# A change to a kernel

A Trainium2 kernel in raw Bass. Each change is traced through the code before it is run; then its result is given, and at the end why.

## The inputs

From the reference program:

~~~python
D_MODEL = 1024
BATCH = 1
SEQ = 512
DEPTH = 1
CHUNK = 64
Q_BLOCK = 128
EPS = 1e-6
H_A = 4
DH_A = 64
W_A = H_A * 2 * DH_A
H_B = 8
DH_B = 64
W_B = H_B * DH_B
H_I = 4
D_I = 64
TOPK_MAX = 256
N_MEM = 256
H_X = 4
DH_X = D_MODEL // H_X
N_GROUPS = 4
EXP_PER_GROUP = 8
N_EXPERTS = N_GROUPS * EXP_PER_GROUP
TOP_K_INNER = 2
D_EXPERT = 512
MOE_BLOCK = 256
IN_WIDTHS = (H_A * 2 * DH_A, H_A * 2 * DH_A, H_A * 2 * DH_A, H_B * DH_B, DH_B, DH_B, H_I * D_I, D_I, H_I)
D_IN = sum(IN_WIDTHS)
IN_SPLITS = tuple(sum(IN_WIDTHS[:i + 1]) for i in range(len(IN_WIDTHS) - 1))
kernel_name = "hybrid_diff_dsa_hiermoe_block"
_drawn_inputs = setup_inputs
def setup_inputs(seed: int = 0) -> dict:
    key = jax.random.key(seed)
    ks = jax.random.split(key, 32)
    def nrm(k, shape, scale):
        return jax.random.normal(k, shape, jnp.float32) * scale
    def gain(k, shape):
        return 1.0 + 0.02 * jax.random.normal(k, shape, jnp.float32)
    L, D = DEPTH, D_MODEL
    return {
        "x": nrm(ks[0], (BATCH, SEQ, D), 1.0),
        "mem": nrm(ks[1], (BATCH, N_MEM, D), 1.0),
        "mix_norm": gain(ks[2], (L, D)),
        "w_in": nrm(ks[3], (L, D, D_IN), D ** -0.5),
        "lam_q1": nrm(ks[4], (L, DH_A), 0.1),
        "lam_k1": nrm(ks[5], (L, DH_A), 0.1),
        "lam_q2": nrm(ks[6], (L, DH_A), 0.1),
        "lam_k2": nrm(ks[7], (L, DH_A), 0.1),
        "diff_subln": gain(ks[8], (L, 2 * DH_A)),
        "w_branch_a": nrm(ks[9], (L, W_A, D), W_A ** -0.5),
        "w_branch_b": nrm(ks[10], (L, W_B, D), W_B ** -0.5),
        "w_gate": nrm(ks[11], (L, D, 2 * D), D ** -0.5),
        "b_gate": nrm(ks[12], (L, 2 * D), 0.02),
        "w_out": nrm(ks[13], (L, D, D), D ** -0.5),
        "cross_norm": gain(ks[14], (L, D)),
        "mem_norm": gain(ks[15], (L, D)),
        "w_cq": nrm(ks[16], (L, D, D), D ** -0.5),
        "w_ckv": nrm(ks[17], (L, D, 2 * D), D ** -0.5),
        "w_co": nrm(ks[18], (L, D, D), D ** -0.5),
        "ffn_norm": gain(ks[19], (L, D)),
        "w_group": nrm(ks[20], (L, D, N_GROUPS), D ** -0.5),
        "b_group": nrm(ks[21], (L, N_GROUPS), 0.01),
        "w_router": nrm(ks[22], (L, D, N_EXPERTS), D ** -0.5),
        "b_router": nrm(ks[23], (L, N_EXPERTS), 0.01),
        "w1": nrm(ks[24], (L, N_EXPERTS, D, D_EXPERT), D ** -0.5),
        "w3": nrm(ks[25], (L, N_EXPERTS, D, D_EXPERT), D ** -0.5),
        "w2": nrm(ks[26], (L, N_EXPERTS, D_EXPERT, D), D_EXPERT ** -0.5),
        "final_norm": gain(ks[27], (D,)),
    }
def setup_inputs(seed=0):
    import zlib
    import numpy as np
    out = dict(_drawn_inputs(seed))
    spreads = {}
    factors = {'lam_q2': 2.759,
     'b_gate': 4.429,
     'cross_norm': 6.169,
     'mem_norm': 8.0,
     'b_group': 56.736,
     'b_router': 33.808,
     'final_norm': 9.706,
     'ffn_norm': 8.0}
    for name, (base, spread) in spreads.items():
        noise = np.random.default_rng([zlib.crc32(name.encode()), seed]).standard_normal(out[name].shape)
        drawn = base * np.exp(spread * noise) if base else spread * noise
        out[name] = __import__('jax').numpy.asarray(drawn.astype(out[name].dtype))
    for name, factor in factors.items():
        out[name] = (out[name] * factor).astype(out[name].dtype)
    return out
~~~

## The kernel

This version passes the check below. Parts that the changes do not touch are left out, as marked.

~~~python
import math
import concourse.bass as bass
from concourse import mybir
EPS = 1e-6
D = 1024
SEQ = 512
P = 128
KT = D // P
TT = SEQ // P
CHUNK = 64
H_A, DH_A = 4, 64
H_B, DH_B = 8, 64
H_I, D_I = 4, 64
K_SEL = min(256, SEQ // 4)
N_MEM = 256
MT = N_MEM // P
H_X = 4
DH_X = D // H_X
NG, EPG = 4, 8
NE = NG * EPG
DE = 512
BLK = 64
TOPK = 2
MAX_OVER = SEQ * TOPK // (BLK + 1) + 1
N_BLOCKS = -(-(NE + MAX_OVER + 1) // 2) * 2
NQ = N_BLOCKS // 2
NOQ = NQ - NE // 2
NONE_AT = 2048
LAMBDA_INIT = 0.8 - 0.6 * math.exp(-0.3 * 0)
BIG = 1e30
TAKEN = -3e38
NROUND = K_SEL // 8
C_QA, C_KA, C_VA = 0, 512, 1024
C_QB, C_KB, C_VB = 1536, 2048, 2112
C_QI, C_KI, C_WI = 2176, 2432, 2496
def build(nc, x, mem, mix_norm, w_in, lam_q1, lam_k1, lam_q2, lam_k2, diff_subln, w_branch_a, w_branch_b,
          w_gate, b_gate, w_out, cross_norm, mem_norm, w_cq, w_ckv, w_co, ffn_norm, w_group, b_group,
          w_router, b_router, w1, w3, w2, final_norm, out):
    f32, f32r, bf16, i32 = mybir.dt.float32, mybir.dt.float32r, mybir.dt.bfloat16, mybir.dt.int32
    ACT, ALU, AX = mybir.ActivationFunctionType, mybir.AluOpType, mybir.AxisListType
    sbuf_at = [-(-nc.sbuf_base // 32) * 32]
    def region(nbytes):
        start = sbuf_at[0]
        sbuf_at[0] += -(-nbytes // 32) * 32
        return start
    def at(name, shape, dtype, start, offset=0):
        return nc.alloc_sbuf_tensor_at(name, shape, dtype, offset=start + offset)
    KB = 1024
    R_RAW = region(48 * KB)
    R_W = region(32 * KB)
    R_A = region(32 * KB)
    R_B = region(32 * KB)
    R_C = region(41 * KB)
    R_H = region(16 * KB)
    R_S = region(8 * KB - 1200)
    WORK1, DIST, ZERO = R_S, R_S + KB, R_S + 3 * KB
    small_at = [4 * KB]
    WCH = 2048
    raw = [at(f"raw{s}", [P, WCH], f32, R_RAW, 8 * KB * s) for s in range(3)]
    whi = [at(f"whi{s}", [P, WCH], f32r, R_W, 8 * KB * s) for s in range(2)]
    wlo = [at(f"wlo{s}", [P, WCH], f32r, R_W, 16 * KB + 8 * KB * s) for s in range(2)]
    E_SLOTS = [R_A, R_RAW + 32 * KB, R_B, R_RAW, R_RAW + 16 * KB, R_W, R_W + 16 * KB, R_B + 16 * KB, R_A + 16 * KB]
    NS = len(E_SLOTS)
    eraw = [at(f"eraw{s}", [P, 2 * WCH], f32, a) for s, a in enumerate(E_SLOTS)]
    xT_hi = at("xT_hi", [P, KT, SEQ], f32r, R_A)
    xT_lo = at("xT_lo", [P, KT, SEQ], f32r, R_A, 16 * KB)
    mg_hi = at("mg_hi", [P, KT, SEQ], f32r, R_A)
    mg_lo = at("mg_lo", [P, KT, SEQ], f32r, R_A, 16 * KB)
    cT_hi = at("cT_hi", [P, KT, SEQ], f32r, R_A)
    cT_lo = at("cT_lo", [P, KT, SEQ], f32r, R_A, 16 * KB)
    xf = at("xf", [P, TT, D], f32, R_A, 16 * KB)
    gates = at("gates", [P, 2 * KT, SEQ], f32, R_B)
    junk_raw = at("junk_raw", [P, D], f32, R_RAW, 44 * KB)
    junk_c = at("junk_c", [P, D], f32, R_C, 36 * KB)
    hn = at("hn", [P, TT, D], f32, R_B)
    qcT = at("qcT", [P, KT, SEQ], f32, R_B)
    oT_lo = at("oT_lo", [P, KT, SEQ], f32r, R_B, 16 * KB)
    vbwi = at("vbwi", [DH_B + H_I, SEQ], f32, R_B)
    qaT = at("qaT", [P, H_A, SEQ], f32, R_C)
    kaT = at("kaT", [P, H_A, SEQ], f32, R_C, 8 * KB)
    va = at("va", [P, TT, 512], f32, R_C, 16 * KB)
    qbT = at("qbT", [P, 4, SEQ], f32, R_C, 24 * KB)
    kbT = at("kbT", [P, SEQ], f32, R_C, 32 * KB)
    kiT = at("kiT", [P, SEQ], f32, R_C, 34 * KB)
    qiT = at("qiT", [P, 2, SEQ], f32, R_C, 36 * KB)
    vb = at("vb", [P, TT, DH_B], f32, R_C, 40 * KB)
    yaT_hi = at("yaT_hi", [P, 4, SEQ], f32r, R_C)
    yaT_lo = at("yaT_lo", [P, 4, SEQ], f32r, R_C, 8 * KB)
    ybT_hi = at("ybT_hi", [P, 4, SEQ], f32r, R_C, 16 * KB)
    ybT_lo = at("ybT_lo", [P, 4, SEQ], f32r, R_H, 8 * KB)
    mrow = at("mrow", [P, MT, D], f32, R_C)
    kcT = at("kcT", [P, KT, N_MEM], f32, R_C, 8 * KB)
    mT_hi = at("mT_hi", [P, KT, N_MEM], f32r, R_C, 16 * KB)
    mT_lo = at("mT_lo", [P, KT, N_MEM], f32r, R_C, 24 * KB)
    vc = at("vc", [P, MT, D], f32, R_C, 32 * KB)
    oT_hi = at("oT_hi", [P, KT, SEQ], f32r, R_C, 16 * KB)
    fT = at("fT", [P, KT, SEQ], f32, R_C, 16 * KB)
    gain_o = at("gain_o", [P, D], f32, R_C, 4 * KB)
    RT = 1988
    rt = at("rt", [P, RT], f32, R_C, 8 * KB)
    NW = 64
    wr = at("wr", [P, KT, NW], f32, R_C, 32 * KB)
    log_part = at("log_part", [P, SEQ], f32, R_C)
    both_rows = at("both_rows", [P, NG + NE], f32, R_C, 2 * KB)
    tri = at("tri", [P, P], bf16, R_C, 40 * KB)
    ones = at("ones", [P, P], bf16, R_C, 40 * KB + 256)
    M_bf = at("M_bf", [P, TT, NE], bf16, R_C, 40 * KB + 512)
    xrow = at("xrow", [P, TT, D], f32, R_H)
    ya = at("ya", [P, TT, 512], f32, R_H)
    h = at("h", [P, TT, D], f32, R_H)
    blk = at("blk", [P, D], f32, R_C, 16 * KB)
    XT = [at(f"XT{b}", [P, KT, P], f32, R_C, (24, 8)[b] * KB) for b in (0, 1)]
    sg = at("sg", [P, DE], f32, R_C, 20 * KB)
    Hs = at("Hs", [P, DE], f32, R_C, 22 * KB)
    HT = at("HT", [P, 4, P], f32, R_C, 28 * KB)
    gg = at("gg", [P, DE], f32, R_C, 30 * KB)
    Yh = at("Yh", [P, D], f32r, R_C)
    Yl = at("Yl", [P, D], f32r, R_C, 32 * KB)
    S = at("S", [P, SEQ], f32r, R_C, 39 * KB)
    diag = at("diag", [P, TOPK * TT, P], f32, R_C)
    slot_row = at("slot_row", [P, TOPK, SEQ], f32, R_C, 12 * KB)
    junk_t = at("junk_t", [P, D], f32, R_C, 8 * KB)
    sg_o = at("sg_o", [P, 4, BLK], f32, R_C, 20 * KB)
    gg_o = at("gg_o", [P, 4, BLK], f32, R_C, 21 * KB)
    XTo = at("XTo", [P, KT, BLK], f32, R_C, 24 * KB)
    HTo = at("HTo", [P, 4, BLK], f32, R_C, 24 * KB)
    Gs_o = at("Gs_o", [P, DE], f32, R_C, 26 * KB)
    Yo = at("Yo", [BLK, D], f32, R_C, 28 * KB)
    lane_o = at("lane_o", [P, TOPK * TT, P], bf16, R_C, 8 * KB)
    Us_o = at("Us_o", [P, DE], f32, R_C, 8 * KB)
    S_o = at("S_o", [BLK, SEQ], f32, R_C, 10 * KB)
    tab_o = at("tab_o", [BLK, TOPK, 2 * NOQ], f32, R_C, 22 * KB + 512)
    pick_o = at("pick_o", [BLK, TOPK, 2 * NOQ], f32, R_C, 22 * KB + 704)
    cur_f = at("cur_f", [BLK, 2], f32, R_C, 22 * KB + 896)
    cur_i = at("cur_i", [BLK, 1], i32, R_C, 22 * KB + 928)
    slot_i, low_i = (at(n, [P, TOPK * TT], i32, R_C, 23 * KB + 32 * i) for i, n in enumerate(("slot_i", "low_i")))
    low_f, pair_f = (at(n, [P, TOPK * TT], f32, R_C, 23 * KB + 64 + 32 * i) for i, n in enumerate(("low_f", "pair_f")))
    count_o = at("count_o", [BLK, 1], f32, R_C, 22 * KB + 960)
    c_o = at("c_o", [BLK, 1], f32, R_C, 22 * KB + 992)
    one_lane = at("one_lane", [P, TOPK * TT, P], bf16, R_C, 34 * KB)
    one_pair = at("one_pair", [P, TOPK * TT, NE // 2], f32, R_C, 36 * KB)
    by_p = at("by_p", [P, TOPK * TT, NE // 2], bf16, R_C, 36 * KB + 512)
# ... lines 143 to 146 left out
    far_p, far_tile, *far_gate = [at(f"far{i}", [P, TOPK * TT, NOQ], bf16, R_C, 36 * KB + 512 + 256 * i) for i in range(5)]
    sbuf = [[at(f"s{a}{m}", [P, SEQ], f32, R_RAW, (32, 36, 24)[a] * KB + 2 * KB * m) for m in (0, 1)]
            for a in range(3)]
    pT = [[at(f"pT{a}{m}", [P, TT, P], f32, R_RAW, (40, 28)[a] * KB + 2 * KB * m) for m in (0, 1)]
          for a in (0, 1)]
    cp = at("cp", [P, 2, TT, N_MEM], f32, R_RAW, 32 * KB)
    cpT = at("cpT", [P, MT, SEQ], f32, R_RAW, 40 * KB)
    def small(name, shape, dtype=f32):
        n = 4
        for s in shape[1:]:
            n *= s
        t = at(name, shape, dtype, R_S, small_at[0])
        small_at[0] += -(-n // 32) * 32
        assert small_at[0] <= 8 * KB - 1200, small_at
        return t
    work = [None, at("work1", [P, 256], f32, WORK1), at("work2", [P, 384], f32, R_RAW, 44 * KB),
            at("work3", [P, 512], f32, R_RAW, 46 * KB)]
    dist = at("dist", [P, SEQ], f32, DIST)
    ident = small("ident", [P, P])
# ... lines 166 to 179 left out
    slot_f = small("slot_f", [P, TOPK * TT])
    twice = small("twice", [P, TOPK * TT])
    x_at = small("x_at", [P, NE // 2], i32)
    lane_col = small("lane_col", [P, 1])
    pair_slots = small("pair_slots", [P, NE // 2])
    pair_gates = small("pair_gates", [P, NE // 2])
    gate_part = [small(f"gate_part{i}", [P, TOPK * TT], bf16) for i in range(3)]
    gate_rest = small("gate_rest", [P, TOPK * TT])
    lane = small("lane", [P, P])
    lane2 = at("lane2", [P, P], f32, ZERO, 512)
    odd_e = small("odd_e", [P, NE])
    gain_x = small("gain_x", [P, KT])
    pairs = small("pairs", [P, NQ])
    p_col = small("p_col", [P, 1])
    tile_col = small("tile_col", [P, TOPK * TT])
    blocks_o = small("blocks_o", [P, 2 * NOQ])
    over_i = small("over_i", [P, 1 + MAX_OVER], i32)
    crows = at("crows", [49, P], f32, R_RAW, 32 * KB)
    lamr = at("lamr", [P, 4, DH_A], f32, R_RAW, 34 * KB)
    lamp = at("lamp", [P, 2, DH_A], f32, R_RAW, 36 * KB)
    rt_at = [0]
    def rview(*shape):
        n = 1
        for s in shape:
            n *= s
        v = rt[:, rt_at[0]:rt_at[0] + n]
        rt_at[0] += n
        assert rt_at[0] <= RT
        return v if len(shape) == 1 else v.rearrange("p (a b) -> p a b", b=shape[1])
    rview(64)
    r_iota, r_iotam = rview(NE), rview(NE)
    r_log, r_el, r_tmp = rview(TT, NG + NE), rview(TT, NE), rview(TT, NE)
    r_oh2 = rview(TOPK * TT, NE)
    r_oh = [r_oh2[:, 0:TT, :], r_oh2[:, TT:, :]]
    r_gmax, r_m1, r_m2, r_least, r_gsum, r_e2, r_d2 = (rview(TT) for _ in range(7))
    r_goh, r_gdif, r_gexp = rview(TT, NG), rview(TT, NG), rview(TT, NG)
    r_rank = rview(TT + 1, NE)
    r_over, r_one, r_end, r_base, r_first, r_rest = (rview(NE) for _ in range(6))
    r_full = rview(SEQ // BLK - 1, NE)
    r_cmp = rview(MAX_OVER, NE)
    r_list = rview(1 + MAX_OVER)
    xrows = nc.dram_tensor("xrows", (SEQ, D), f32).ap()
    ps = [nc.alloc_psum_tensor(f"ps{b}", [P, 512], f32) for b in range(8)]
    win = w_in[0].rearrange("(k p) n -> p k n", p=P)
    wg = w_gate[0].rearrange("(k p) n -> p k n", p=P)
    wa = w_branch_a[0].rearrange("(k p) n -> p k n", p=P)
    wb = w_branch_b[0].rearrange("(k p) n -> p k n", p=P)
    wo = w_out[0].rearrange("(k p) n -> p k n", p=P)
    wcq = w_cq[0].rearrange("(k p) n -> p k n", p=P)
    wckv = w_ckv[0].rearrange("(k p) n -> p k n", p=P)
    wco = w_co[0].rearrange("(k p) n -> p k n", p=P)
    chunks = []
    def fm_chunk(src, c0):
        chunks.append((256, [(src[:, :, c0:c0 + 256], 0, KT, 0, 256)]))
        return len(chunks) - 1
    def tm_chunks(src, c0):
        for half in (0, 1):
            chunks.append((512, [(src[:, 4 * half:4 * half + 4, c0:c0 + 512], 0, 4, 0, 512)]))
        return len(chunks) - 2
    chunks.append((128, [(win[:, :, c:c + 64], 0, KT, o, 64) for o, c in ((0, C_KB), (64, C_KI))]))
    CH_K = 0
    chunks.append((68, [(win[:, :, C_VB:C_VB + 64], 0, KT, 0, 64), (win[:, :, C_WI:C_WI + 4], 0, KT, 64, 4)]))
    CH_VBWI = 1
    CH_QI = fm_chunk(win, C_QI)
    CH_QA = [fm_chunk(win, C_QA + 256 * j) for j in (0, 1)]
    CH_KA = [fm_chunk(win, C_KA + 256 * j) for j in (0, 1)]
    CH_VA = tm_chunks(win, C_VA)
    CH_QB = [fm_chunk(win, C_QB + 256 * j) for j in (0, 1)]
    CH_G = [fm_chunk(wg, 256 * j) for j in range(8)]
    CH_BR = []
    for j in range(4):
        chunks.append((256, [(wa[:, :, 256 * j:256 * j + 256], 0, 4, 0, 256),
                             (wb[:, :, 256 * j:256 * j + 256], 4, 8, 0, 256)]))
        CH_BR.append(len(chunks) - 1)
    CH_WO = [tm_chunks(wo, 512 * n) for n in (0, 1)]
    CH_CK = [fm_chunk(wckv, 256 * j) for j in range(4)]
    CH_CV = [tm_chunks(wckv, D + 512 * n) for n in (0, 1)]
    CH_CQ = [fm_chunk(wcq, 256 * j) for j in range(4)]
    CH_CO = [tm_chunks(wco, 512 * n) for n in (0, 1)]
    NCH = len(chunks)
    RING = 3
    raw_dmas = [0] * RING
    raw_need = []
    for n, (_, parts) in enumerate(chunks):
        raw_dmas[n % RING] += len(parts)
        raw_need.append(16 * raw_dmas[n % RING])
    def chunk_cols(n):
        ncol, parts = chunks[n]
        return ncol * max(k1 for _, _, k1, _, _ in parts)
    A_UNITS = [("A", qt, hd) for qt in range(TT) for hd in range(H_A)]
    B_UNITS = [("B", qt, pair) for qt in range(TT) for pair in range(H_B // 2)]
    UNITS = A_UNITS + B_UNITS
    steps = [("norm", "x"), ("cols",), ("split", 0)]
    steps += [("xT", k) for k in range(KT)] + [("split", 1)]
    def fm(n, js=(0, 1)):
        for j in js:
            steps.append(("fm", n, j))
        if n + 2 < NCH:
            steps.append(("split", n + 2))
    def tm(n, kind, between=()):
        steps.append(("tm", n, kind, 0))
        steps.append(("split", n + 2))
        steps.extend(between)
        steps.append(("tm", n, kind, 1))
        steps.extend([("tmout", n, kind)])
        if n + 3 < NCH:
            steps.append(("split", n + 3))
    fm(CH_K, (0,))
    steps.append(("vbwi",))
    steps.append(("split", CH_VBWI + 2))
    steps += [("fm", CH_QI, 0), ("vbwiT",), ("fm", CH_QI, 1), ("split", CH_QI + 2), ("lambda",)]
    selecting = [("index", qt, hd) for qt in range(1, TT) for hd in range(H_I)]
    selecting += [("topk", qt, r) for qt in range(1, TT) for r in range(NROUND)]
    def select(n=2):
        steps.extend(selecting[:n])
        del selecting[:n]
    for n in CH_QA + CH_KA:
        for j in (0, 1):
            steps.append(("fm", n, j))
            if j == 1:
                steps.append(("split", n + 2))
            select(4 if selecting[0][:2] != ("topk", 2) else 3)
    steps.append(("tm", CH_VA, "va", 0))
    select(5)
    steps += [("split", CH_VA + 2), ("score", 0), ("score", 1), ("tm", CH_VA, "va", 1)]
    select(5)
    steps += [("tmout", CH_VA, "va"), ("split", CH_VA + 3)]
    steps += [("exp", 0), ("exp", 1), ("score", 2)]
    for n in CH_QB:
        steps.append(("fm", n, 0))
        if n == CH_QB[1]:
            steps.append(("fin", 0))
        select(2)
        steps.append(("fm", n, 1))
        steps.append(("split", n + 2))
        select(2)
    gate_tiles = [(CH_G[g // 2], g % 2) for g in range(2 * KT)]
    for u in range(len(UNITS)):
        steps.append(("tr", u))
        if u + 1 < len(UNITS):
            steps.append(("fin", u + 1))
        if u + 3 < len(UNITS):
            _, qt, _ = UNITS[u + 3]
            assert not any(q <= qt for _, q, _ in selecting) or UNITS[u + 3][0] == "A"
            steps.append(("score", u + 3))
        if u + 2 < len(UNITS):
            steps.append(("exp", u + 2))
        if u % 4 == 0 and u:
            steps.append(("split", CH_G[u // 4 - 1] + 2))
        if u < 2 * len(gate_tiles):
            n, j = gate_tiles[u // 2]
            steps.append(("fm" if u % 2 else "fm_half", n, j))
        steps.append(("av", u))
        if u < 2 * TT or u >= len(A_UNITS):
            select(1)
        if u == len(UNITS) - 2:
            steps.append(("yanorm",))
    n = CH_BR[0]
    steps += [("sigmoid", 0), ("merge_b", n, 0)] + [("yT", "a", j) for j in range(4)] + [("merge_b", n, 1)]
    steps += [("split", CH_G[-1] + 2)] + [("sigmoid", i) for i in range(1, KT // 2)]
    for n in CH_BR:
# ... lines 341 to 368 left out
    steps += [("cav", H_X - 2), ("cfin", H_X - 1)]
    n = CH_CO[0]
    steps += [("tm", n, "co0", 0), ("ctr", H_X - 1), ("tm_last", n, "co0"), ("split", n + 2), ("cav", H_X - 1),
              ("tm", n, "co0", 1), ("tmout", n, "co0"), ("split", n + 3)]
    steps += [("tm", CH_CO[1], "co1", 0)]
    steps += [("co", 0), ("co", 1), ("fT", 0), ("hv", 0), ("hv", 1), ("hc", 0), ("hc", 1), ("hx", 0), ("co", 2), ("fT", 1),
              ("part", 0), ("hv", 2), ("hx", 1), ("co", 3), ("hc", 2), ("part", 1), ("fT", 2), ("hv", 3), ("fT", 3),
              ("part", 2), ("partout", 0), ("hx", 2), ("part", 3), ("hc", 3), ("partout", 1), ("hx", 3), ("logits",)]
    steps = [s for s in steps if s[0] != "split" or s[1] < NCH]
    steps += [("norm", "h2"), ("rank",), ("x_at",)]
    use, fills = {}, [0]
    def fill(*key):
        use[key] = (fills[0] % 8, fills[0] // 8)
        fills[0] += 1
    for s in steps:
        kind = s[0]
        if kind == "fm_half":
            fill("fm", *s[1:])
        elif s in use:
            continue
        elif kind in ("cols", "xT", "mT", "cT", "fm", "vbwi", "vbwiT", "index", "yT", "rank", "x_at", "av"):
# ... lines 390 to 406 left out
        elif kind in ("cscore", "ctr", "cav"):
            for m in (0, 1):
                fill(*s, m)
    bank_uses = [max([n + 1 for b, n in use.values() if b == bank] or [0]) for bank in range(8)]
    sem = nc.alloc_semaphore
    bank_full = [sem(f"bank_full{b}") for b in range(8)]
    bank_free = [sem(f"bank_free{b}") for b in range(8)]
    raw_loaded = [sem(f"raw_loaded{s}") for s in range(RING)]
    e_loaded = [sem(f"e_loaded{s}") for s in range(NS)]
    w_hi, w_lo, half_used = sem("w_hi"), sem("w_lo"), sem("half_used")
    in_loaded, mem_loaded, h_loaded, gain_loaded = (sem(n) for n in ("in_loaded", "mem_loaded", "h_loaded", "gain_loaded"))
# ... lines 418 to 445 left out
    NORMS, SUM_UPTO, OUT_UPTO, NORM_NO = {}, {}, {}, {}
# ... lines 447 to 453 left out
    T_NO = {}
# ... lines 455 to 457 left out
    def kv(qt):
        return P * (qt + 1)
    halves = [s[1] for s in steps if s[0] == "tm" and s[3] == 0]
    def used_when(n):
        if n in halves:
            return half_used, halves.index(n) + 1
        if n - 1 in halves:
            key = ("tm", n - 1, (MT if n - 1 in CH_CV else TT) - 1)
        elif n == CH_VBWI:
            key = ("vbwi",)
        elif n == CH_K:
            key = ("fm", n, 0)
        elif n in CH_BR:
            key = ("merge", n, 1, 0)
        else:
            key = ("fm", n, 1)
        return bank_full[use[key][0]], use[key][1] + 1
    MERGES = [s for s in steps if s[0] == "merge"]
    LAST_CAV = ("cav", H_X - 1, 1)
    NPAIR = NE // 2
    SEQ_W = []
# ... lines 479 to 482 left out
    W_AT = {ec: n for n, ec in enumerate(SEQ_W)}
    def both_used(p, c):
        return W_AT[2 * p + 1, c] + 1
    HALVED = [(0, 0), (0, 1), (0, 2), (1, 0), (1, 1), (NPAIR - 1, 1), (NPAIR - 1, 2)]
    LOADS, PLACE, LAST_OF = [], {}, {}
    took = [0]
    def take_place(parts):
        slot = took[0] % NS
        took[0] += 1
        for e, c, n, start in parts:
            free_at = max([LAST_OF.get((slot, start + WCH * i), 0) for i in range(n)])
            LOADS.append((slot, start, e, c, n, free_at))
        upto = 16 * sum(load[0] == slot for load in LOADS)
        for e, c, n, start in parts:
            for i in range(n):
                PLACE[e, c + i] = slot, start + WCH * i, upto
        last = max(W_AT[e, c + n - 1] for e, c, n, _ in parts)
        for i in (0, 1):
            LAST_OF[slot, WCH * i] = last + 1
    for e, c in SEQ_W:
        if e % 2 or c % 2:
            continue
        if (e // 2, c // 2) in HALVED:
            for half in (0, 1):
                take_place([(e, c + half, 1, 0), (e + 1, c + half, 1, WCH)])
        else:
            for m in (0, 1):
                take_place([(e + m, c, 2, 0)])
    COMB = [(t, n) for t in range(TT) for n in (0, 1)]
    NC = len(COMB)
    COMB_BANK = [(6, 3, 4, 5)[i % 4] for i in range(NC)]
    def comb_bank(p, j):
        return (6, 3, 7, 1)[j % 4] if p == NPAIR - 2 and j >= NC // 2 else COMB_BANK[j]
    LAST_COMB = [(0, 0), (1, 0), (0, 1), (1, 1), (2, 0), (2, 1), (3, 0), (3, 1)]
    U_BANK = [2, 0]
    OUT_ACT = 1
    LAST_BANK = [6, 3, 1, 2, 0, 7, 4, 5]
    w1v = w1[0].rearrange("e (p k) n -> e p k n", k=8)
    w3v = w3[0].rearrange("e (p k) n -> e p k n", k=8)
    w2v = w2[0].rearrange("e (p k) n -> e p k n", k=4)
    w2v_last = w2[0].rearrange("e (k p) n -> e p k n", p=P)
    def expert_src(e, c, n):
        v = (w1v, w3v, w2v)[c // 2]
        if c >= 4 and isinstance(e, int) and e // 2 == NPAIR - 1:
            v = w2v_last
        rows = 4 if c < 4 else 2
        k = slice(rows * (c % 2), rows * (c % 2 + n))
        if isinstance(e, int):
            return v[e, :, k]
        return v[bass.ds(e, 1), :, k].rearrange("e p k n -> (e p) k n")
    def row_tile(kk):
        return slice(kk, D, 8)
    def hidden_tile(ff, p=0):
        return slice(P * ff, P * ff + P) if p == NPAIR - 1 else slice(ff, DE, 4)
    def place_view(slot, start, c, n):
        return eraw[slot][:, start:start + WCH * n].rearrange("p (k n) -> p k n", n=512 if c < 4 else D)
    block = nc.Block()
    with block:
        @block.sync
        def _(sp):
            sp.dma_start(crows[0:8, :], mix_norm[0].rearrange("(k p) -> k p", p=P)).then_inc(in_loaded, 16)
            sp.dma_start(crows[8:16, :], cross_norm[0].rearrange("(k p) -> k p", p=P)).then_inc(in_loaded, 16)
            sp.dma_start(crows[16:24, :], mem_norm[0].rearrange("(k p) -> k p", p=P)).then_inc(in_loaded, 16)
            sp.dma_start(crows[24:40, :], b_gate[0].rearrange("(k p) -> k p", p=P)).then_inc(in_loaded, 16)
            sp.dma_start(crows[40:41, :], diff_subln).then_inc(in_loaded, 16)
            sp.dma_start(crows[41:49, :], ffn_norm[0].rearrange("(k p) -> k p", p=P)).then_inc(in_loaded, 16)
            for i, v in enumerate((lam_q1, lam_k1, lam_q2, lam_k2)):
                sp.dma_start(lamr[:, i, :], v[0, :].partition_broadcast(P)).then_inc(in_loaded, 16)
            def load_chunk(n):
                if n >= RING:
                    sp.wait_ge(w_lo, n - RING + 1)
                ncol, parts = chunks[n]
                dst = raw[n % RING][:, 0:chunk_cols(n)].rearrange("p (k n) -> p k n", n=ncol)
                for src, k0, k1, c0, nc_ in parts:
                    sp.dma_start(dst[:, k0:k1, c0:c0 + nc_], src).then_inc(raw_loaded[n % RING], 16)
            def load_expert(n):
                slot, start, e, c, halves, _ = LOADS[n]
                sp.dma_start(place_view(slot, start, c, halves), expert_src(e, c, halves)).then_inc(e_loaded[slot], 16)
            def load_place(slot):
                for n in range(2 * slot, 2 * slot + 2):
                    assert LOADS[n][0] == slot
                    load_expert(n)
            for s in steps:
                if s == ("norm", "h2"):
                    b, n = use[LAST_CAV]
                    sp.wait_ge(bank_full[b], n + 1)
                    sp.dma_start(gain_x[:, :], ffn_norm[0].rearrange("(p k) -> p k", k=KT)).then_inc(gain_loaded, 16)
                    sp.dma_start(gain_o[:, :], final_norm.partition_broadcast(P)).then_inc(gain_loaded, 16)
                    sp.dma_start(wr[:, :, 0:NG], w_group[0].rearrange("(k p) n -> p k n", p=P)).then_inc(gain_loaded, 16)
                    sp.dma_start(wr[:, :, NG:NG + NE], w_router[0].rearrange("(k p) n -> p k n", p=P)).then_inc(gain_loaded, 16)
                    sp.dma_start(rt[:, 0:NG], b_group[0, :].partition_broadcast(P)).then_inc(gain_loaded, 16)
                    sp.dma_start(rt[:, NG:NG + NE], b_router[0, :].partition_broadcast(P)).then_inc(gain_loaded, 16)
                    for n in (1, 2):
                        load_place(n)
                elif s[0] == "split":
                    if s[1] == 0:
                        for n in range(RING - 1):
                            load_chunk(n)
                    if s[1] + RING - 1 < NCH:
                        load_chunk(s[1] + RING - 1)
                elif s == ("cscore", H_X - 1):
                    b, n = use["fm", CH_CQ[-1], 1]
                    sp.wait_ge(bank_full[b], n + 1)
                    load_place(0)
            for n, places in ((3, (0, 1)), (4, (2,))):
                sp.wait_ge(w_lo, [c for c in range(NCH) if c % RING in places][-1] + 1)
                load_place(n)
            b, n = use["tm", CH_CO[1], TT - 1]
            sp.wait_ge(bank_full[b], n + 1)
            for n in range(5, NS - 1):
                load_place(n)
            sp.wait_ge(xf_stored, 16 * TT)
            sp.wait_ge(blk_loaded, 16)
            load_place(NS - 1)
            for n in range(2 * NS, len(LOADS)):
                sp.wait_ge(e_wused, LOADS[n][-1])
                load_expert(n)
            sp.wait_ge(slots_done, 1)
            n_over = sp.value_load(over_i[0:1, 0:1], min_val=0, max_val=MAX_OVER)
            with sp.If(n_over > 0):
                with sp.Fori(NE, n_over + NE) as i:
                    e = sp.value_load(over_i[0:1, bass.ds(i - (NE - 1), 1)], min_val=0, max_val=NE - 1)
                    sp.wait_ge(e_wused, len(SEQ_W))
                    sp.wait_ge(over_pe, i * 5 - (NE * 5 - 1))
                    for c in range(6):
                        sp.dma_start(place_view(c // 2, WCH * (c % 2), c, 1), expert_src(e, c, 1)).then_inc(over_loaded, 16)
            for t in (0, 2, 1, 3):
                sp.wait_ge(out_scaled[t], 1)
                sp.dma_start(out[0, P * t:P * t + P, :], h[:, t, :]).then_inc(out_done, 16)
            sp.wait_ge(out_done, 16 * TT)
        @block.gpsimd
        def _(pool):
            links = [0]
            def link(ins):
                links[0] += 1
                ins.then_inc(pool_chain, 1)
                pool.wait_ge(pool_chain, links[0])
            link(pool.memset(ident[:, :], 0.0))
            link(pool.affine_select(out=ident[:, :], in_=ident[:, :], compare_op=ALU.not_equal, fill=1.0,
                                    base=0, pattern=[[-1, P]], channel_multiplier=1))
            link(pool.memset(ones_f[:, :], 1.0))
            pool.iota(dist[:, :], pattern=[[-1, SEQ]], base=SEQ - P, channel_multiplier=1,
                      allow_small_or_imprecise_dtypes=True).then_inc(const_done, 1)
            for row, second, rank in ((lane, BLK, 1), (lane2, 1, 2)):
                for half in (0, 1):
                    places = row[:, BLK * half:BLK * half + BLK].rearrange("p (x m u) -> p x m u", m=8, u=4)
                    for odd, up, base in ((0, 1, 0), (1, -1, 15)):
                        pool.iota(places[:, :, :, odd::2], pattern=[[32 * rank, 2], [up * rank, 8], [16 * rank, 2]],
                                  base=base * rank + second * half, channel_multiplier=0, allow_small_or_imprecise_dtypes=True)
            for dst, pattern, base, up in ((pairs, [[2 * BLK, NQ]], 0, 0), (odd_e, [[0, NE // 2], [1, 2]], 0, 0), (p_col, [[0, 1]], 0, 1),
                                           (tile_col, [[0, TOPK], [P, TT]], -NONE_AT, 0),
                                           (blocks_o, [[1, 2], [2, NOQ]], 0, 0)):
                pool.iota(dst[:, :], pattern=pattern, base=base, channel_multiplier=up, allow_small_or_imprecise_dtypes=True)
            pool.wait_ge(mg_low, len(MERGES))
            pool.dma_start(mrow[:, :, :], mem[0].rearrange("(t p) n -> p t n", p=P)).then_inc(mem_loaded, 16)
            pool.dma_start(h[:, :, :], x[0].rearrange("(t p) n -> p t n", p=P)).then_inc(h_loaded, 16)
            b, n = use[LAST_CAV]
            pool.wait_ge(bank_full[b], n + 1)
            link(pool.memset(wr[:, :, NG + NE:], 0.0))
            link(pool.memset(ones[:, :], 1.0))
            link(pool.affine_select(out=tri[:, :], in_=ones[:, :], compare_op=ALU.is_gt, fill=0.0,
                                    base=0, pattern=[[1, P]], channel_multiplier=-1))
            pool.iota(rt[:, 64:64 + NE], pattern=[[1, NE]], base=0, channel_multiplier=0,
                      allow_small_or_imprecise_dtypes=True).then_inc(const_done, 1)
            def take_pair(p):
                pool.memset(blk[:, :], 0.0).then_inc(cleared, 1)
                pool.wait_ge(cleared, p + 1)
                if p == 0:
                    pool.wait_ge(xf_stored, 16 * TT)
                    pool.wait_ge(x_found, 1)
                pool.indirect_dma_start(out=blk[:, :], out_offset=None, in_=xrows,
                                        in_offset=bass.IndirectOffsetOnAxis(ap=x_at[:, p:p + 1], axis=0),
                                        bounds_check=SEQ - 1, oob_is_err=False).then_inc(blk_loaded, 16)
            pool.wait_ge(onehots, 1)
            take_pair(0)
            pool.wait_ge(xt_done, 1)
            take_pair(1)
            for p in range(2, NPAIR):
                pool.wait_ge(xt_done, p)
                take_pair(p)
            pool.wait_ge(slots_done, 1)
            n_over = pool.value_load(over_i[0:1, 0:1], min_val=0, max_val=MAX_OVER)
            with pool.If(n_over > 0):
                with pool.Fori(NE, n_over + NE) as i:
                    pool.wait_ge(over_found, i - (NE - 1))
                    pool.sem_inc(over_seen, 1)
                    pool.memset(blk[0:BLK, :], 0.0).then_inc(over_clear, 1)
                    pool.wait_ge(over_clear, i - (NE - 1))
                    pool.sem_inc(over_seen, 1)
                    pool.indirect_dma_start(out=blk[0:BLK, :], out_offset=None, in_=xrows,
                                            in_offset=bass.IndirectOffsetOnAxis(ap=cur_i[:, 0:1], axis=0),
# ... lines 674 to 678 left out
        def _(act):
            def tile_of(*key):
                b, n = use[key]
                act.wait_ge(bank_full[b], n + 1)
                return ps[b]
            def freed(*key):
                return bank_free[use[key][0]]
            def copied(*key):
                b, n = use[key]
                act.wait_ge(bank_free[b], n + 1)
            def root(name, c, step=0):
                act.wait_ge(n_mean, NORM_NO[name] + step)
                act.activation(sqr[:, c], vv[:, c], ACT.Sqrt).then_inc(n_root, 1)
# ... lines 692 to 709 left out
            def store_row(t):
                act.wait_ge(n_out, OUT_UPTO["h1"] + t + 1)
                act.dma_start(xrows[P * t:P * t + P, :], xf[:, t, :]).then_inc(xf_stored, 16)
            for t in range(TT):
                act.dma_start(xrow[:, t, :], x[0, P * t:P * t + P, :]).then_inc(x_loaded[t], 16)
            for s in steps:
# ... lines 716 to 727 left out
                elif kind == "co":
# ... lines 729 to 731 left out
                    act.wait_ge(n_sum, SUM_UPTO["h1"] + t)
                    copied("tm", CH_CO[1], t)
                    act.activation(junk_c[:, :], h[:, t, :], ACT.Square, accum_out=ss[:, t:t + 1]).then_inc(n_sum, 1)
                elif kind == "hv":
# ... lines 736 to 754 left out
                elif kind == "split":
                    n = s[1]
                    act.wait_ge(raw_loaded[n % RING], raw_need[n])
                    if n >= 2:
                        act.wait_ge(*used_when(n - 2))
                    w = chunk_cols(n)
                    act.activation(whi[n % 2][:, 0:w], raw[n % RING][:, 0:w], ACT.Copy).then_inc(w_hi, 1)
                elif kind in ("xT", "mT", "cT"):
                    k = s[1]
# ... lines 764 to 815 left out
                        p = tile_of("tm", n, t)
# ... lines 817 to 872 left out
                elif kind == "cscore":
                    hx = s[1]
                    for m in (0, 1):
                        act.wait_ge(cmax_done, 2 * hx + m + 1)
                        for a in (0, 1):
                            qt = 2 * m + a
                            e = act.activation(cp[:, hx % 2, qt, :],
                                               ps[use[("cscore", hx, m)][0]][:, N_MEM * a:N_MEM * a + N_MEM],
                                               ACT.Exp, bias=nmax[:, hx % 2, qt:qt + 1],
                                               accum_out=ssum[:, hx % 2, qt:qt + 1])
# ... lines 883 to 898 left out
            def rows_kept(p):
                act.wait_ge(xt_done, p + 1)
                if p >= 2:
                    act.wait_ge(e_wused, both_used(p - 2, 3))
                act.wait_ge(gain_loaded, 16 * 6)
                for k in range(4):
                    ins = act.activation(XT[p % 2][:, k, :], ps[0][:, P * k:P * k + P], ACT.Copy, scale=gain_x[:, k:k + 1])
                ins.then_inc(xt_kept, 1)
            def hidden(p):
                act.wait_ge(turned, p + 1)
                if p:
                    act.wait_ge(e_wused, both_used(p - 1, 5))
                act.activation(HT[:, :, :], ps[3][:, :].rearrange("p (f n) -> p f n", n=P), ACT.Copy).then_inc(ht_kept, 1)
            def last_hidden(half):
                p = NPAIR - 1
                act.wait_ge(turned, p + half + 1)
                act.wait_ge(e_wused, both_used(p - 1, 5))
                act.activation(HT[:, 2 * half:2 * half + 2, :],
                               ps[U_BANK[half]][:, 0:2 * P].rearrange("p (f n) -> p f n", n=P),
                               ACT.Copy).then_inc(ht_kept, 1)
            def output(p):
                if p:
                    act.wait_ge(comb_made, NC * p)
                for n in (0, 1):
                    if n == 0:
                        act.wait_ge(y_half, p + 1)
                    else:
                        act.wait_ge(e_wused, both_used(p, 5))
                    act.activation(Yh[:, 512 * n:512 * n + 512], ps[4 + n][:, :], ACT.Copy).then_inc(yh_kept, 1)
# ... lines 928 to 975 left out
        def _(dve):
            links = [0]
            def link(ins):
                links[0] += 1
                ins.then_inc(dve_chain, 1)
                dve.wait_ge(dve_chain, links[0])
            def tile_of(*key):
                b, n = use[key]
                dve.wait_ge(bank_full[b], n + 1)
                return ps[b]
            def freed(*key):
                return bank_free[use[key][0]]
            def copied(*key):
                b, n = use[key]
                dve.wait_ge(bank_free[b], n + 1)
            def inverse_root(name, n, c, step=0):
                v, r, w = vv[:, c], rs[:, c], nw[:, c]
                if name != "x" and step == 0:
                    dve.wait_ge(n_out, OUT_UPTO[name] - NORMS[name])
                dve.tensor_scalar(v, ss[:, c], 1.0 / n, EPS, ALU.mult, ALU.add).then_inc(n_mean, 1)
                dve.wait_ge(n_root, NORM_NO[name] + step)
                link(dve.reciprocal(r, sqr[:, c]))
                link(dve.tensor_tensor(w, r, r, ALU.mult))
                link(dve.tensor_tensor(w, w, v, ALU.mult))
                link(dve.tensor_scalar(w, w, -0.5, 1.5, ALU.mult, ALU.add))
                link(dve.tensor_tensor(r, r, w, ALU.mult))
# ... lines 1002 to 1014 left out
            def norm_of_tile(name, t):
                dve.wait_ge(n_sum, SUM_UPTO[name] - TT + t + 1)
                inverse_root(name, D, slice(t, t + 1), t)
                dve.scalar_tensor_tensor(h[:, t, :], h[:, t, :], rs[:, t:t + 1], gain_o[:, :],
                                         ALU.mult, ALU.mult).then_inc(n_out, 1)
            for s in steps:
# ... lines 1021 to 1039 left out
                elif kind == "split":
                    n = s[1]
                    w = chunk_cols(n)
                    dve.wait_ge(w_hi, n + 1)
                    dve.tensor_tensor(wlo[n % 2][:, 0:w], raw[n % RING][:, 0:w],
                                      whi[n % 2][:, 0:w].bitcast(f32), ALU.subtract).then_inc(w_lo, 1)
                elif kind in ("xT", "mT", "cT"):
                    k = s[1]
# ... lines 1048 to 1131 left out
                elif kind == "co":
                    t = s[1]
                    v = h[:, t, 512:1024]
                    dve.tensor_tensor(v, tile_of("tm", CH_CO[1], t)[:, :], v, ALU.add).then_inc(freed("tm", CH_CO[1], t), 1)
                    if t == 0:
                        dve.wait_ge(gain_loaded, 16 * 6)
# ... lines 1138 to 1179 left out
                        dve.tensor_tensor(v, tile_of("tm", n, t)[:, :], v, ALU.add).then_inc(freed("tm", n, t), 1)
# ... lines 1181 to 1205 left out
            def first_max(values, width, best, onehot, tmp, least):
                wide = [P, TT, width]
                im = r_iotam[:, 0:width].unsqueeze(1).to_broadcast(wide)
                link(dve.tensor_reduce(best, values, AX.X, ALU.max))
                link(dve.tensor_tensor(tmp, values, best.unsqueeze(2).to_broadcast(wide), ALU.is_equal))
                link(dve.tensor_tensor(tmp, tmp, im, ALU.mult))
                link(dve.tensor_reduce(least, tmp, AX.X, ALU.min))
                link(dve.tensor_tensor(onehot, im, least.unsqueeze(2).to_broadcast(wide), ALU.is_equal))
# ... lines 1214 to 1225 left out
            def pair_hots(one_pair, values):
                for v, col in values:
                    if col is None:
                        ins = dve.tensor_scalar(v[:, :, :], one_pair[:, :, :], p_col[:, 0:1], None, ALU.mult)
                    else:
                        ins = dve.tensor_tensor(v[:, :, :], one_pair[:, :, :],
                                                col[:, :].unsqueeze(2).to_broadcast(one_pair.shape), ALU.mult)
                return ins
            def lane_hots(one_lane, lane, places):
                wide = [P, TOPK * TT, P]
                return dve.tensor_tensor(one_lane[:, :, :], lane[:, :].unsqueeze(1).to_broadcast(wide),
                                         places[:, :].unsqueeze(2).to_broadcast(wide), ALU.is_equal)
            link(dve.tensor_tensor(one_pair[:, :, :], r_oh2[:, :, 0::2], r_oh2[:, :, 1::2], ALU.add))
            pair_hots(one_pair, [(by_p, None), (by_tile, tile_col)])
# ... lines 1240 to 1291 left out
            def rows_kept(p):
                dve.wait_ge(xt_done, p + 1)
                if p >= 2:
                    dve.wait_ge(e_wused, both_used(p - 2, 3))
                dve.tensor_tensor(XT[p % 2][:, 4:8, :], ps[7][:, :].rearrange("p (k n) -> p k n", n=P),
                                  gain_x[:, 4:8].unsqueeze(2).to_broadcast([P, 4, P]), ALU.mult).then_inc(xt_kept, 1)
            def owned(p):
                slots = pair_slots[:, p:p + 1]
                dve.tensor_scalar(S[:, :], slot_row[:, 0, :], slots, None, ALU.is_equal).then_inc(s_done, 1)
                dve.wait_ge(s_done, 2 * p + 1)
                dve.scalar_tensor_tensor(S[:, :], slot_row[:, 1, :], slots, S[:, :].bitcast(f32),
                                         ALU.is_equal, ALU.add).then_inc(s_done, 1)
            def rest(p):
                for n in (0, 1):
                    dve.wait_ge(yh_kept, 2 * p + n + 1)
                    c = slice(512 * n, 512 * n + 512)
                    dve.tensor_tensor(Yl[:, c], ps[4 + n][:, :], Yh[:, c].bitcast(f32), ALU.subtract).then_inc(yl_kept, 1)
            def add_one(no, t, n, bank):
                dve.wait_ge(comb_made, no + 1)
                if no >= NC:
                    dve.wait_ge(comb_added, no + 1 - NC // 2)
                v = h[:, t, 512 * n:512 * n + 512]
                dve.tensor_tensor(v, ps[bank][:, :], v, ALU.add).then_inc(comb_added, 1)
            def add_half(p, half):
                for j in range(NC // 2 * half, NC // 2 * (half + 1)):
                    add_one(NC * p + j, *COMB[j], comb_bank(p, j))
# ... lines 1318 to 1360 left out
                def far_link(ins):
                    far_links[0] += 1
                    ins.then_inc(over_chain, 1)
                    dve.wait_ge(over_chain, far_links[0])
# ... lines 1365 to 1416 left out
        def _(pe):
            def opened(*key):
                b, n = use[key]
                if n:
                    pe.wait_ge(bank_free[b], n)
                return ps[b]
            def full(*key):
                return bank_full[use[key][0]]
            def copied(*key):
                b, n = use[key]
                pe.wait_ge(bank_free[b], n + 1)
            def product(o, ahi, alo, bhi, blo, start, stop):
                pe.matmul(o, ahi, bhi, start=start, stop=False)
                pe.matmul(o, ahi, blo, start=False, stop=False)
                return pe.matmul(o, alo, bhi, start=False, stop=stop)
            def wview(n):
                ncol = chunks[n][0]
                return (w[n % 2][:, 0:chunk_cols(n)].rearrange("p (k n) -> p k n", n=ncol) for w in (whi, wlo))
            def pair_table(o, one_lane, lanes, values):
                for j in range(TOPK * TT):
                    for v in values:
                        ins = pe.matmul(o, one_lane[:, j, lanes], v[:, j, :], start=(j == 0 and v is values[0]),
                                        stop=(j == TOPK * TT - 1 and v is values[-1]))
                return ins
            IDLE_BANK = [b for b in range(8) if b not in [use[k][0] for k in (("logits",), ("rank",), ("x_at",))]][0]
            def stay_awake(n):
                for _ in range(n):
                    pe.matmul(ps[IDLE_BANK][:, 0:256], ident[:, :], gain_o[:, 0:256], start=True, stop=True)
            for s in steps:
                kind = s[0]
                if kind == "cols":
                    pe.wait_ge(const_done, 1)
                    for _ in range(22):
                        pe.matmul(ps[use["xT", 0][0]][:, 0:P], ident[:, :], ident[:, :], start=True, stop=True)
                    for t in range(TT):
                        pe.wait_ge(n_out, t + 1)
# ... lines 1453 to 1461 left out
                elif kind == "fT":
                    t = s[1]
                    copied("tm", CH_CO[1], t)
                    for half in (0, 1):
                        o = opened(*s, half)
# ... lines 1467 to 1470 left out
                elif kind == "co":
                    t = s[1]
                    n = CH_CO[1]
                    pe.wait_ge(w_lo, n + 2)
                    bhi, blo = wview(n + 1)
                    for k in range(4):
                        a = slice(P * t, P * t + P)
                        ins = product(ps[use["tm", n, t][0]][:, :], oT_hi[:, 4 + k, a], oT_lo[:, 4 + k, a],
                                      bhi[:, k, :], blo[:, k, :], False, k == 3)
                    ins.then_inc(full("tm", n, t), 1)
# ... lines 1481 to 1497 left out
                elif kind in ("fm", "fm_half"):
# ... lines 1499 to 1509 left out
                    if halved:
                        ks = range(KT // 2) if kind == "fm_half" else range(KT // 2, KT)
                    o = (ps[use["fm", n, j][0]] if halved and kind == "fm" else opened("fm", n, j))[:, 0:ncol]
                    ahi, alo = wview(n)
                    c = slice(P * j, P * j + P)
# ... lines 1515 to 1535 left out
                elif kind == "tm":
# ... lines 1537 to 1551 left out
                    for ts, ks in passes:
# ... lines 1553 to 1555 left out
                        for t in ts:
                            o = opened("tm", n, t) if half == 0 else ps[use[("tm", n, t)][0]]
                            a = slice(P * t, P * t + P)
                            for k in ks:
# ... lines 1560 to 1678 left out
                elif kind == "part":
                    t = s[1]
                    key = "partout", t // (TT - 1)
                    if t == 0:
                        pe.wait_ge(const_done, 2)
                        pe.wait_ge(router_scaled, 2)
                    o = opened(*key) if t in (0, TT - 1) else ps[use[key][0]]
                    c0 = P * (t % (TT - 1))
                    for half in (0, 1):
# ... lines 1688 to 1717 left out
            def transpose_rows(p):
                pe.wait_ge(blk_loaded, 16 * (p + 1))
                if p:
                    pe.wait_ge(xt_kept, 2 * p)
                for k in range(KT):
                    ins = pe.transpose(ps[7 * (k // 4)][:, P * (k % 4):P * (k % 4) + P], blk[:, row_tile(k)], ident[:, :])
                ins.then_inc(xt_done, 1)
            def up(p, c, ks=range(4)):
                at_ = [PLACE[2 * p + m, c] for m in (0, 1)]
                for slot, _, upto in at_:
                    pe.wait_ge(e_loaded[slot], upto)
                for k in ks:
                    kk = 4 * (c % 2) + k
                    for m, (slot, first, _) in enumerate(at_):
                        rows = slice(BLK * m, BLK * m + BLK)
                        ins = pe.matmul(ps[1 + c // 2][rows, :], XT[p % 2][:, kk, rows], eraw[slot][:, first + 512 * k:first + 512 * k + 512],
                                        start=(kk == 0), stop=(kk == KT - 1))
                        if k == 3:
                            ins.then_inc(e_wused, 1)
# ... lines 1737 to 1754 left out
            def turn_last(half):
                p = NPAIR - 1
                pe.wait_ge(h_done, p + half + 1)
                for ff in (2 * half, 2 * half + 1):
                    ins = pe.transpose(ps[U_BANK[half]][:, P * (ff % 2):P * (ff % 2) + P], Hs[:, hidden_tile(ff, p)], ident[:, :])
                ins.then_inc(turned, 1)
            def turn_hidden(p):
                pe.wait_ge(h_done, p + 1)
                if 0 < p < NPAIR - 1:
                    pe.wait_ge(comb_added, NC * p)
                for ff in range(4):
                    ins = pe.transpose(ps[3][:, P * ff:P * ff + P], Hs[:, hidden_tile(ff)], ident[:, :])
                ins.then_inc(turned, 1)
# ... lines 1768 to 1785 left out
            def combine(t, n, bank):
                o = ps[bank][:, :]
                c = slice(512 * n, 512 * n + 512)
                pe.matmul(o, S[:, P * t:P * t + P], Yh[:, c], start=True, stop=False)
                pe.matmul(o, S[:, P * t:P * t + P], Yl[:, c], start=False, stop=True).then_inc(comb_made, 1)
            def combine_half(p, half):
                pe.wait_ge(s_done, 2 * p + 2)
                pe.wait_ge(yl_kept, 2 * p + 2)
                for j in range(NC // 2 * half, NC // 2 * (half + 1)):
                    if half and comb_bank(p, j) == COMB_BANK[j]:
                        pe.wait_ge(comb_added, NC * p + j - NC // 2 + 1)
                    combine(*COMB[j], comb_bank(p, j))
# ... lines 1798 to 1837 left out
            for b in range(8):
                if bank_uses[b] and b != use["x_at",][0]:
                    pe.wait_ge(bank_free[b], bank_uses[b])
            pe.wait_ge(x_found, 1)
# ... lines 1842 to 1894 left out
_INS = ["x", "mem", "mix_norm", "w_in", "lam_q1", "lam_k1", "lam_q2", "lam_k2", "diff_subln", "w_branch_a",
        "w_branch_b", "w_gate", "b_gate", "w_out", "cross_norm", "mem_norm", "w_cq", "w_ckv", "w_co", "ffn_norm",
        "w_group", "b_group", "w_router", "b_router", "w1", "w3", "w2", "final_norm"]
def kernel(**inputs):
# ... lines 1899 to 1903 left out
    for name in _INS:
        a = np.ascontiguousarray(inputs[name])
        arrays[f"in_{name}"] = a
        args[name] = nc.dram_tensor(f"in_{name}", a.shape, mybir.dt.from_np(a.dtype), kind="ExternalInput").ap()
    out = nc.dram_tensor("out", (1, SEQ, D), mybir.dt.float32, kind="ExternalOutput").ap()
# ... lines 1909 to 1911 left out
~~~

## The check

Each version is built for the chip and then run in the instruction-level simulator with its race detector on. The run must end, and the outputs must be finite and agree with the reference within bounds. A version can fail by a data race, a semaphore race, a deadlock, NaN or inf, wrong values, a read of memory that it has not written, or a refusal by the build. The simulator fills memory that was never written with NaN and refuses most reads of bytes that still belong to an earlier tile.

## Change 1, to the kernel above

~~~diff
--- before.py
+++ after.py
@@ -57,9 +57,10 @@
     small_at = [4 * KB]
     WCH = 2048
     raw = [at(f"raw{s}", [P, WCH], f32, R_RAW, 8 * KB * s) for s in range(3)]
-    whi = [at(f"whi{s}", [P, WCH], f32r, R_W, 8 * KB * s) for s in range(2)]
-    wlo = [at(f"wlo{s}", [P, WCH], f32r, R_W, 16 * KB + 8 * KB * s) for s in range(2)]
-    E_SLOTS = [R_A, R_RAW + 32 * KB, R_B, R_RAW, R_RAW + 16 * KB, R_W, R_W + 16 * KB, R_B + 16 * KB, R_A + 16 * KB]
+    whi = [at(f"whi{s}", [P, WCH], f32r, R_W, 16 * KB * s) for s in range(2)]
+    wlo = [at(f"wlo{s}", [P, WCH], f32r, R_W, 16 * KB * s + 8 * KB) for s in range(2)]
+    CO_PART = 1
+    E_SLOTS = [R_A, R_RAW + 32 * KB, R_B, R_RAW, R_RAW + 16 * KB, R_W + 16 * KB * CO_PART, R_W + 16 * KB * (1 - CO_PART), R_B + 16 * KB, R_A + 16 * KB]
     NS = len(E_SLOTS)
     eraw = [at(f"eraw{s}", [P, 2 * WCH], f32, a) for s, a in enumerate(E_SLOTS)]
     xT_hi = at("xT_hi", [P, KT, SEQ], f32r, R_A)
@@ -257,6 +258,7 @@
     CH_CQ = [fm_chunk(wcq, 256 * j) for j in range(4)]
     CH_CO = [tm_chunks(wco, 512 * n) for n in (0, 1)]
     NCH = len(chunks)
+    assert CH_CO[0] % 2 == CO_PART
     RING = 3
     raw_dmas = [0] * RING
     raw_need = []
@@ -587,10 +589,11 @@
             for n, places in ((3, (0, 1)), (4, (2,))):
                 sp.wait_ge(w_lo, [c for c in range(NCH) if c % RING in places][-1] + 1)
                 load_place(n)
-            b, n = use["tm", CH_CO[1], TT - 1]
-            sp.wait_ge(bank_full[b], n + 1)
-            for n in range(5, NS - 1):
-                load_place(n)
+            for chunk, places in ((CH_CO[0], (5,)), (CH_CO[1], range(6, NS - 1))):
+                b, n = use["tm", chunk, TT - 1]
+                sp.wait_ge(bank_full[b], n + 1)
+                for n in places:
+                    load_place(n)
             sp.wait_ge(xf_stored, 16 * TT)
             sp.wait_ge(blk_loaded, 16)
             load_place(NS - 1)
~~~

### Trace

1. The diff, hunk by hunk.
 - Hunk 1 moves `whi[s]` to R_W + 16 KB·s and `wlo[s]` to R_W + 16 KB·s + 8 KB. It adds `CO_PART = 1` and gives E_SLOTS[5] = R_W + 16 KB·CO_PART and E_SLOTS[6] = R_W + 16 KB·(1 − CO_PART).
 - Hunk 2 adds `assert CH_CO[0] % 2 == CO_PART`.
 - Hunk 3 is on the sync queue. The single wait on `use["tm", CH_CO[1], TT - 1]` before places 5, 6, 7 becomes two waits: `use["tm", CH_CO[0], TT - 1]` before place 5, and CH_CO[1]'s before places 6 and 7.

2. Layout of R_W, which has 32 KB per partition. Each `whi`/`wlo` is 2048 × 4 = 8 KB. whi0 is 0–8, wlo0 is 8–16, whi1 is 16–24 and wlo1 is 24–32 KB. The four are disjoint and fill the region exactly. Slot 5 (`eraw[5]`, 4096 × 4 = 16 KB) now covers 16–32 KB, which is whi1 and wlo1. Slot 6 covers 0–16 KB, which is whi0 and wlo0. All starts remain multiples of 32, and no total changes.

3. Does the assert hold? Counting chunks: K 0, VBWI 1, QI 2, QA 3–4, KA 5–6, VA 7–8, QB 9–10, G 11–18, BR 19–22, WO 23–26, CK 27–30, CV 31–34, CQ 35–38, CO 39–42. So CH_CO = [39, 41] and NCH = 43. 39 % 2 = 1 = CO_PART, and the build goes past it.

4. Which chunks live in which half at the end? Splits write `whi[n % 2]` and `wlo[n % 2]`. Chunk 39 goes to half 1, 40 to half 0, 41 to half 1 and 42 to half 0. The last tenant of whi1/wlo1, under slot 5, is chunk 41, the first half of CH_CO[1]. The last tenant of whi0/wlo0, under slot 6, is chunk 42.

5. Who reads chunk 41? The steps are `("tm", 39, "co0", 0)`, the `tm_last`, split 41, `("tm", 39, "co0", 1)`, `tmout`, split 42, then `("tm", CH_CO[1], "co1", 0)`, and afterwards `("co", t)`. The `co` branch takes `bhi, blo = wview(n + 1)` with n = 41, so chunk 42, and issues `product(..., False, k == 3)`, with start False and with `oT_hi[:, 4 + k, a]`. The first four k tiles therefore come from the earlier step `("tm", 41, "co1", 0)`. The helper `used_when` agrees: a chunk in `halves` is finished at `half_used`, and chunk 41 is in `halves`. The body of the tm branch is partly left out, but chunk 41's reader is the half-0 tm step.

6. What does sync wait for before place 5? Place 3 comes first, behind `sp.wait_ge(w_lo, ...)` for the last chunk with c % 3 in (0, 1). That is 42, so w_lo ≥ 43. Place 4 needs c % 3 == 2, chunk 41, so w_lo ≥ 42, already met. Then comes the new wait: `bank_full` of ("tm", 39, 3), which is complete when tm 39's half 1 has been multiplied for t = 3. Then `load_place(5)` issues LOADS 10 and 11 into 16–32 KB of R_W.

7. Do these waits cover the writers of chunk 41? Split 41 on ScalarE increments w_hi to 42, and VectorE's subtract takes w_lo to 42. Sync holds w_lo ≥ 43, so both writes are over, and no write-against-write problem is left in that half.

8. Do they cover the reader? Question: could w_lo = 43 imply that tm 41's half 0 has run? Split 42 on ScalarE waits `used_when(40)`. Since 40 − 1 = 39 is in `halves`, that is `bank_full` of ("tm", 39, 3). VectorE's split 42 waits `w_hi` ≥ 43. Neither depends on tm 41. In the step list, split 42 comes immediately before `("tm", 41, "co1", 0)`, and TensorE issues that step after tm 39's half 1. So the chain to place 5 is: tm 39 half 1 ends, split 42 hi, split 42 lo, place 3, place 4, place 5. The chain to chunk 41's reads is: tm 39 half 1 ends, then tm 41 half 0. Both leave the same event and nothing printed joins them.

9. Does another wait earlier on the sync queue close it? The last earlier waits are for `("norm", "h2")` in the step loop: `bank_full` of LAST_CAV = ("cav", 3, 1). The cav of head 3 precedes `("tm", 39, "co0", 1)` in the step order, so it says nothing of tm 41. Places 1 and 2 follow it without waiting. Chunk loads wait on w_lo up to 42 − 3 + 1 = 40. No sync wait names `half_used`, and the SDMA engines do not wait on semaphores, as the Trainium skill's DMA page says; any wait must sit on the issuing queue.

10. What did the old wait do? ("tm", 41, 3) is filled by `ins.then_inc(full("tm", n, t), 1)` in the `co` step for t = 3, after every read of chunk 41 and of 42. Removing it ahead of place 5 leaves the TensorE reads of chunk 41 (four k tiles, four token tiles, three matmuls each, 48 in all) without a guard against two 8 KB-per-partition DMA writes over whi1 and wlo1.

11. Could the timing alone keep them apart? Each place moves 2 MiB and the queue holds several places ahead of it, so the bytes may land after the 48 matmuls. That is not an order: the two accesses have no semaphore path, and the race detector looks for one.

12. Remaining places. Place 6 over whi0/wlo0 waits for ("tm", 41, 3), which follows all reads of chunk 42; closed. Place 7 is R_B + 16 KB, `oT_lo`, read by `co` up to t = 3, also behind that wait; closed. Place 8 keeps its waits. The overflow loop uses slots 0–2 only. `LOADS[n][0] == slot` is unaffected, since only addresses change.

13. Semaphores and hang: the new wait asks for a lower event than the one that follows it, so no cycle is added, and no increments change.

14. Weighing: one fault stands, the DMA of expert slot 5 writing whi1/wlo1 while TensorE may still read chunk 41. It is unordered on every schedule, so a race report is expected ahead of any wrong value. The forecast is a data race in SBUF.

Verdict before the run: it fails with a data race (chance of passing: 4 in 100).

### Result

The version failed with a data race.

~~~text
RaceCondition: Single-core race (core 0)
WRITE(eraw5_61) without proper synchronization with prior op READ(whi1_53) which is PE instruction #2382, but this WRITE is only synchronized with PE instructions through #2343. The current op is SDMA packets on HWDGE queue of SP (qSPDynamicHW) engines 0,1,2,3,4,5,6,7,8,9,10,11,12,13,14,15 (#75 on engine 0).
Prior Instruction I-7102 :  PE Matmult out=[dt.float32@ps1_set:[[512, 128], [1, 512]]] in=[dt.float32r@whi1_53_set:[[2048, 128], [1, 512]], dt.float32r@oT_lo_77_set+384:[[4096, 128], [1, 128]]] start_tensor_calc=False stop_tensor_calc=False tile_size=(128, 128) tile_position=(0, 0) 
Current Instruction I-331 :  SP DMACopy wait:S[bank_full1]>=37 out=[dt.float32@eraw5_61_set:[[4096, 128], [1, 2048]]] in=[dt.float32@in_w1_set+1050624:[[4096, 128], [1, 2048]]] queue=qSPDynamicHW mode=Copy oob_is_err=True cce_op=AluOpType.bypass single_packet=False ant_dge_precooked=True  update:S[e_loaded5]+=16
~~~

## Trying a fix

Step 10 found it: `eraw5_61` is expert slot 5, `whi1_53` holds chunk 41, and `bank_full1` >= 37 is chunk 39's last event, covering TensorE through #2343. Read #2382 is 39 matmuls later. Place 5 needs an event behind `("tm", 41, "co1", 0)`; `("co", 0)` supplies one.

~~~diff
--- before.py
+++ after.py
@@ -590,6 +590,6 @@
                 sp.wait_ge(w_lo, [c for c in range(NCH) if c % RING in places][-1] + 1)
                 load_place(n)
-            for chunk, places in ((CH_CO[0], (5,)), (CH_CO[1], range(6, NS - 1))):
-                b, n = use["tm", chunk, TT - 1]
+            for t, places in ((0, (5,)), (TT - 1, range(6, NS - 1))):
+                b, n = use["tm", CH_CO[1], t]
                 sp.wait_ge(bank_full[b], n + 1)
                 for n in places:
~~~

The fill of ("tm", 41, 0) is incremented by the last matmul of `("co", 0)`, which TensorE issues after every read of chunk 41. Chunk 42, still read by later `co` steps, lies in the other half, under slot 6, which keeps the last wait. The writers are covered by `w_lo` >= 43. No semaphore or byte is added, and the event never needs place 5, so no cycle arises. The left-out tm body is the small remaining risk. Chance of passing: 94 in 100.

The patched version passed the check.

The pass confirms that an event behind chunk 41's reads closes the race; the patched version was not run on a chip. The patch cures the fault and still loads place 5 ahead of the wait for `("tm", 41, 3)`, though behind a later event than the change used. It waits for slightly more than needed: the 12 matmuls of `("co", 0)`, which read chunk 42, could have overlapped the load as well. For chunk 41, `used_when` names a closer event, a count of `half_used`; the lines that increment it are left out.

## Why change 1 failed

The deciding rule is that a DMA that overwrites a buffer must be ordered after an engine's last read of it; it comes from the code's waits, and the message bears it out. The starting kernel kept place 5 behind `use["tm", CH_CO[1], TT - 1]`, after all those reads. The Trainium skill's overview says engines are unsynchronized, so a chip could multiply expert weights as `w_co`; not run, timing-dependent.

The trace in hindsight. The forecast was right. Step 8 decided it, since split 42 waits only for chunk 39's group, and step 9 excluded the other sync waits; both hold. Step 5 inferred the reader from `wview(n + 1)`, `half_used` and the steps, with the `tm` body partly left out; the message's `whi1` read settles it. The patched version's pass shows no second fault hidden behind the first.

To carry over. When a buffer's reload is moved ahead of an existing wait, find the buffer's last tenant and that tenant's last reader, and check that the new wait, or another wait still ahead of the reload, orders the reload after that reader; waits that cover only the tenant's writers do not.
